# A change to a kernel

A Trainium2 kernel in raw Bass. Each change is traced through the code before it is run; then its result is given, and at the end why.

## The inputs

From the reference program:

~~~python
D_MODEL = 1024
BATCH = 1
SEQ = 256
DEPTH = 2
CTX_LEN = 256
GRID_W = 64
HEAD_DIM = 64
SSM_WIDTH = 512
SSM_GROUP = 16
SSM_GROUPS = SSM_WIDTH // SSM_GROUP
SSM_STATE = 64
DT_MIN = 0.001
DT_MAX = 0.1
GQA_HEADS = 8
GQA_KV_HEADS = 2
GQA_WIDTH = GQA_HEADS * HEAD_DIM
GQA_KV_WIDTH = GQA_KV_HEADS * HEAD_DIM
NA_HEADS = 8
NA_WIDTH = NA_HEADS * HEAD_DIM
NA_WIN_H = 8
NA_WIN_W = 16
Q_BLOCK = 128
ROPE_BASE = 10000.0
N_BRANCH = 3
IN_WIDTHS = (SSM_WIDTH, GQA_WIDTH, GQA_KV_WIDTH, GQA_KV_WIDTH, NA_WIDTH, NA_WIDTH, NA_WIDTH, N_BRANCH * D_MODEL)
IN_WIDTH = sum(IN_WIDTHS)
N_EXPERTS = 16
N_EXPERT_GROUPS = 4
EXPERTS_PER_GROUP = N_EXPERTS // N_EXPERT_GROUPS
TOP_K = 2
EXPERT_FF = 512
NORM_EPS = 1e-6
kernel_name = "hybrid_s5_gqa_natten_moe_dit"
~~~

The reference program's inputs, by name, type and shape:

~~~text
x: float32 [1, 256, 1024]
c: float32 [1, 1024]
ctx: float32 [1, 256, 1024]
c_ctx: float32 [1024]
w_mod: float32 [2, 1024, 6144]
b_mod: float32 [2, 6144]
norm1_g: float32 [2, 1024]
norm2_g: float32 [2, 1024]
w_in: float32 [2, 1024, 5888]
ssm_lam_re: float32 [2, 2, 32, 64]
ssm_lam_im: float32 [2, 2, 32, 64]
ssm_log_dt: float32 [2, 2, 32]
ssm_b_re: float32 [2, 2, 32, 64, 16]
ssm_b_im: float32 [2, 2, 32, 64, 16]
ssm_c_re: float32 [2, 2, 32, 16, 64]
ssm_c_im: float32 [2, 2, 32, 16, 64]
ssm_d: float32 [2, 512]
ssm_w_glu: float32 [2, 512, 512]
gqa_q_norm_g: float32 [2, 64]
gqa_k_norm_g: float32 [2, 64]
na_rpb: float32 [2, 8, 15, 31]
w_branch: float32 [2, 3, 512, 1024]
w_out: float32 [2, 1024, 1024]
router_w: float32 [1024, 16]
router_b: float32 [16]
moe_w_gate: float32 [2, 16, 1024, 512]
moe_w_up: float32 [2, 16, 1024, 512]
moe_w_down: float32 [2, 16, 512, 1024]
final_norm_g: float32 [1024]
~~~

## The kernel

This version passes the check below. Parts that the changes do not touch are left out, as marked.

~~~python
import math
from contextlib import ExitStack
import numpy as np
import concourse.bass as bass
from concourse import mybir
F32 = mybir.dt.float32
ALU = mybir.AluOpType
ACT = mybir.ActivationFunctionType
AX = mybir.AxisListType
P = 128
D = 1024
KD = D // P
# ... lines 13 to 29 left out
NQ = NGRP // GQ
# ... lines 31 to 70 left out
CON, N_CON = columns(("head_mean", P), ("rot", P), ("cos", LAT), ("sin", LAT), ("rw", KD * 32),
                     ("ident", P), ("model_mean", P), ("iota", BS), ("far_cols", GRID_W), ("rb", NEXP), ("fg", KD),
# ... lines 73 to 208 left out
def backbone(nc, xT, wpack, misc, ssm, dskip, rpb, const, outT):
    ctx = ExitStack()
    with ctx:
        def sb(name, shape):
            return ctx.enter_context(nc.sbuf_tensor(name, shape, F32))
        def sem(name):
            return ctx.enter_context(nc.semaphore(name))
# ... lines 216 to 219 left out
        sorted_in = nc.dram_tensor("sorted_in", [SORTED, D], F32, kind="Internal").ap()
        sorted_out = nc.dram_tensor("sorted_out", [SORTED, D], F32, kind="Internal").ap()
# ... lines 222 to 224 left out
        con = sb("con", [P, N_CON])
# ... lines 226 to 234 left out
        work = sb("work", [P, D])
# ... lines 236 to 304 left out
        in_and_out, a7 = cut(a7, [RINGED, D])
# ... lines 306 to 320 left out
        early_slots = a7 - RINGED * D // 2
        assert a7 <= third
        ht, a7 = cut(third + SLOT - NTOK // P * D, [NTOK // P, D])
        spare_rows = a7 - NTOK // P * D - D
        assert early_slots <= a7 - NTOK // P * D and a8 <= spare_rows and a7 - LAT // P * D <= third
# ... lines 326 to 333 left out
        soon_rows = [ring[:, RING - 2 + t // 2, t % 2 * D:(t % 2 + 1) * D] for t in range(NTOK // P)]
        late_rows = [twin[t][:, D:2 * D] for t in range(NTOK // P)]
        tile_ps = ctx.enter_context(nc.psum_tensor("tile_ps", [P, BANKS, 512], F32))
        turn_ps = ctx.enter_context(nc.psum_tensor("turn_ps", [P, 2, 512], F32))
        out_ps = ctx.enter_context(nc.psum_tensor("out_ps", [P, 2, 512], F32))
# ... lines 339 to 342 left out
        extra_slots = [[in_quarters(arena[:, spare_rows:spare_rows + D]), in_quarters(kv[:])],
                       [in_quarters(con[:, 0:D]), in_quarters(work[:])],
                       [in_quarters(roots[:]), h[:, KD // 2:, CTX:]]]
        place_rows, part_rows, place_diag, part_diag = (h[:, k:k + 2, CTX:] for k in range(0, KD, 2))
        sum_bank = [turn_ps[:, 0, :], turn_ps[:, 1, :], out_ps[:, 0, :], out_ps[:, 1, :]]
        gu_bank = [tile_ps[:, 0, 0:P], turn_ps[:, 0, 0:P]]
        hid_bank = [tile_ps[:, 2, 0:2 * BS1], turn_ps[:, 1, 0:2 * BS1]]
        rows_bank, y_bank = tile_ps[:, 1, 0:256], tile_ps[:, 3, 0:256]
        first_bank = [y_bank, tile_ps[:, 1, 256:512], out_ps[:, 0, 0:256], out_ps[:, 1, 0:256]]
# ... lines 352 to 357 left out
        dve_link, act_link, pool_link = sem("dve_link"), sem("act_link"), sem("pool_link")
# ... lines 359 to 363 left out
        z_full, z_free = sems("z_full", 2), sems("z_free", 2)
        y_full, y_free = sem("y_full"), sem("y_free")
# ... lines 366 to 399 left out
        def c(name):
            return con[:, CON[name]]
# ... lines 402 to 453 left out
        def _(sp):
            sp.dma_start(con[:], const_dram).then_inc(const_in, 16)
# ... lines 456 to 467 left out
            for l in range(LAYERS):
# ... lines 469 to 513 left out
                for n in range(N_EARLY[l], N_READY[l]):
                    load(rest_of[l][n], rest_in[n], first + n_static + 2 * RING + n)
                if N_READY[l] < RING:
                    sp.wait_ge(spread_out, 16 * n_spread[l])
                    sp.wait_ge(first_full, RINGED)
                    for n in range(N_READY[l], RING):
                        load(rest_of[l][n], rest_in[n], first + n_static + 2 * RING + n)
                sp.wait_ge(route_done, l + 1)
                sp.wait_ge(turns_done, l + 1)
                if l:
                    freed = None
                    for e in range(SHELVES, NEXP):
                        weights = weights_of(sp, e)
                        for n in range(RING):
                            i = e * RING + n
                            if i == FIFO - 1:
                                sp.wait_ge(spread_full, 2)
                            if i >= FIFO:
                                held, part = divmod(i - FIFO, RING)
                                if held != freed:
                                    freed, done = held, before(sp, held + 1)
                                if part < 4:
                                    sp.wait_ge(quarter_done[part], done)
                                elif part == 4:
                                    sp.wait_ge(down_full[l], done)
                            slot, arrived, _ = fifo(i)
                            if i % FIFO < SHELVES * RING:
                                load(slot, arrived, weights + (first + n_static + n))
                                continue
                            for half in range(2):
                                src = wpack[bass.ds(weights + (first + n_static + n), 1), :, half * D:(half + 1) * D]
                                sp.dma_start(slot[half], src.rearrange("a p (k n) -> (a p) k n", k=4)).then_inc(arrived, 16)
                    break
                for e in range(SHELVES, NEXP):
                    last = before(sp, e - 1 if e == NEXP - 1 else e - SHELVES + 1)
                    weights = weights_of(sp, e)
                    for n in range(RING):
                        if n == 0:
                            sp.wait_ge(gu_full[l], last * GU_STEPS[l])
                        if n == 4:
                            sp.wait_ge(down_full[l], last)
                        load(shelf_slots(l, e)[n], shelf_in(l, e, n)[0], weights + (first + n_static + n))
            for m in range(KD):
                sp.wait_ge(fin_done, m + 1)
                sp.dma_start(outT[m * P:(m + 1) * P, :], h[:, m, CTX:]).then_inc(stored, 16)
            sp.wait_ge(stored, 16 * KD)
        @block.tensor
        def _(pe):
            def mm(out, lhsT, rhs, start=True, stop=True):
                return nc.tensor.matmul(out, lhsT, rhs, start=start, stop=stop)
            def slot(l, name, parts=KD):
                n = AT[l][name]
                pe.wait_ge(slot_in[n % RING], 16 * (loads_before(l, n % RING) + n // RING + 1))
                return ring[:, n % RING, :].rearrange("p (k n) -> p k n", k=parts)
            def begin_job(job, ins, l=None):
                n = RELEASE[job[0] if l is None else l].get(job, 0)
                if n:
                    ins.then_inc(slot_used, n)
            def product(job, terms, out=None, begin=True, end=True):
                if begin:
                    wait_bank(pe, job)
                out = bank(job) if out is None else out
                for k, (lhsT, rhs) in enumerate(terms):
                    ins = mm(out, lhsT, rhs, k == 0, k == len(terms) - 1)
                    if k == 0 and begin:
                        begin_job(job, ins)
                if end:
                    full(job, ins)
            def mean_square(job, total, nn, c0):
                wait_bank(pe, job)
                for k in range(KD):
                    pe.wait_ge(sq_done, sq_before[nn] + k + 1)
                    g = k % 4
                    ins = mm(bank(job)[32 * g:32 * g + 32, c0:], c("thirty"), h[:, k, c0:], k < 4, k >= 4)
                    if k == 0 and job[0] < LAYERS:
                        begin_job(job, ins)
                full(job, ins)
                wait_bank(pe, total)
                wait_taken(pe, job)
                full(total, mm(bank(total)[:, c0:], c("model_mean"), qsq[:, c0:]))
# ... lines 594 to 599 stand in the diff
            def modulation(l, n, during):
                job = (l, "mr", n)
                wait_bank(pe, job)
                for half in range(2):
                    w = slot(during, ("mod", l, n, half), 4)
                    for k in range(4):
                        ins = mm(bank(job)[32 * k:32 * k + 32, :], csil[:, 4 * half + k, :], w[:, k, :],
                                 half == 0, half == 1)
                        if k == 0:
                            begin_job((*job, half), ins, during)
                full(job, ins)
            def modulation_columns(l, n):
                wait_taken(pe, (l, "mr", n))
                job = (l, "mc", n)
                wait_bank(pe, job)
                for t in range(4):
                    ins = mm(bank(job)[:, 2 * t:2 * t + 2], mrow[:, t * P:(t + 1) * P], c("rows"))
                full(job, ins)
            def projection(job, c0):
                l, kind, m = (*job, 0)[:3]
                if kind in ("qa", "qn", "kn"):
                    project(job, slot(l, (kind, m // 2)), m % 2, h, 0 if kind == "kn" else c0)
                elif kind == "ka":
                    project(job, slot(l, ("kv", 0)), 0, h, 0)
                elif kind == "va":
                    w = slot(l, ("kv", 0))
                    for t in range(NTOK // P):
                        product(job, [(h[:, k, t * P:(t + 1) * P], w[:, k, P:]) for k in range(KD)],
                                bank(job)[:, t * P:(t + 1) * P], t == 0, t == NTOK // P - 1)
                else:
                    for n in range(2):
                        w = slot(l, ("vn", n))
                        product(job, [(h[:, k, m * P:(m + 1) * P], w[:, k, :]) for k in range(KD)],
                                bank(job)[:, n * 256:(n + 1) * 256], n == 0, n == 1)
            def experts_on_chip(l):
                gu, hid_turned, y = tile_ps[:, 0, 0:256], tile_ps[:, 2, 0:4 * BS1], tile_ps[:, 3, 0:256]
                rows_out_of, rows_turned = tile_ps[:, 1, 0:256], tile_ps[:, 1, 256:512]
                group = lambda q: slice(q * BS1, (q + 1) * BS1)
                def arrived(e, n):
                    slot, here, loads = fifo(e * RING + n)
                    pe.wait_ge(here, loads)
                    if isinstance(slot, list):
                        return lambda k: slot[k // 4][:, k % 4]
                    v = slot if len(slot.shape) == 3 else slot.rearrange("p (k n) -> p k n", k=KD)
                    return lambda k: v[:, k]
                def pick_rows(r):
                    pe.wait_ge(hot_done, 2 + r + 1)
                    for t in range(2):
                        for q in range(4):
                            ins = mm(rows_out_of[group(q)], hot1[:, t, :], ht[:, t, q * 256:(q + 1) * 256], t == 0, t == 1)
                    ins.then_inc(row_full, 1)
                def turn_rows(r):
                    pe.wait_ge(hrow_ready[l], r + 1)
                    for h2 in range(2):
                        ins = nc.tensor.transpose(rows_turned[:, h2 * P:(h2 + 1) * P], hrow1[:, h2 * P:(h2 + 1) * P],
                                                  c("ident"))
                    ins.then_inc(turned_in[l], 1)
                def gate_up(e, r):
                    pe.wait_ge(hsT_done[l], r + 1)
                    for k in range(KD):
                        if k % 2 == 0:
                            w = arrived(e, k // 2)
                        for q in range(4):
                            ins = mm(gu[group(q)], hsT1[:, k % 2, group(k // 2)], w(k % 2 * 4 + q), k == 0, k == KD - 1)
                        if k % 2:
                            ins.then_inc(quarter_done[k // 2], 1)
                def turn_hidden(r):
                    pe.wait_ge(rows_built, 2)
                    pe.wait_ge(hid_done[l], r + 1)
                    for f in range(2):
                        ins = nc.tensor.transpose(hid_turned[:, f * 2 * BS1:(f + 1) * 2 * BS1],
                                                  hid1[:, f * P:(f + 1) * P], c("ident")[0:2 * BS1, 0:2 * BS1])
                    ins.then_inc(turned_hid[l], 1)
                def add_to_tokens(r, last=False):
                    pe.wait_ge(y_taken[l], r + 2)
                    pe.wait_ge(share_done, r + 2)
                    for h2 in range(2):
                        for q in range(4):
                            ins = mm(sum_bank[q][:, h2 * 256:(h2 + 1) * 256], ysb1[group(q), h2 * P:(h2 + 1) * P],
                                     share1[group(q)], False, last and h2 == 1)
                    ins.then_inc(sum_done, 1)
                def down(e, r):
                    slots = [arrived(e, 4 + half) for half in range(2)]
                    pe.wait_ge(hidT_done[l], r + 1)
                    for half in range(2):
                        for f in range(2):
                            for n in range(4):
                                ins = mm(y[group(n)], hidT1[:, f, group(half)], slots[half](4 * f + n),
# ... lines 688 to 693 left out
                for n, v in enumerate((place_diag, part_diag)):
                    pe.wait_ge(diag_done, n + 1)
                    mm(tile_ps[:, 2 + n, :], c("model_mean"), v).then_inc(spread_full, 1)
                now = 0
                for e in range(NEXP):
                    after = before(pe, e + 1)
                    with pe.Fori(now, after) as r:
                        gate_up(e, r)
                        turn_rows(r + 1)
                        add_to_tokens(r - 1)
                        turn_hidden(r)
                        pe.wait_ge(hsT_done[l], r + 2)
                        pick_rows(r + 2)
                        down(e, r)
                    now = after
                add_to_tokens(now - 1, True)
                job = (l + 1, "ms1")
                pe.wait_ge(hrow_ready[l], now + 2)
                pe.wait_ge(hsT_done[l], now + 1)
                wait_bank(pe, job)
                for k in range(KD):
                    pe.wait_ge(sq_done, sq_before[2 * l + 2] + k + 1)
                    ins = mm(bank(job)[:, CTX:], c("model_mean"), h[:, k, CTX:], k == 0, k == KD - 1)
                full(job, ins)
            pe.wait_ge(const_in, 48)
            pe.wait_ge(csil_done, 1)
            for l in range(LAYERS):
                c0 = 0 if l == 0 else CTX
                if l:
                    warm(5)
                else:
                    mean_square((0, "ms1"), (0, "ms1_sum"), 0, 0)
                    for n in range(MOD1):
                        modulation(0, n, 0)
                        modulation_columns(0, n)
                for m in range(KW):
                    if m == 0:
                        w = slot(l, ("u", 0))
                        wait_bank(pe, (l, "u", 0))
                        for k in range(KD):
                            pe.wait_ge(h_done, 2 * l * KD + k + 1)
                            if k % 2:
                                pe.wait_ge(h_odd, 2 * l * (KD // 2) + k // 2 + 1)
                            ins = mm(bank((l, "u", 0)), w[:, k, 0:P], h[:, k, :], k == 0, k == KD - 1)
                            if k == 0:
                                begin_job((l, "u", 0), ins)
                        full((l, "u", 0), ins)
                    else:
                        project((l, "u", m), slot(l, ("u", m // 2)), m % 2, h, 0)
                fill = projections(l)
                projection(fill[0], c0)
                for q in range(NQ + 1):
                    if q < NQ:
                        pe.wait_ge(wm_done, l * NQ + q + 1)
                        for r in range(2):
                            job = (l, "wt", q, r)
                            wait_bank(pe, job)
                            for g in range(GQ):
                                ins = nc.tensor.transpose(bank(job)[:, g * P:(g + 1) * P],
                                                          wm[:, r, g].rearrange("p h j -> p (h j)"), c("ident"))
                            full(job, ins)
                    if q:
                        o = q - 1
                        job = (l, "st", o)
                        wait_bank(pe, job)
                        for r in range(2):
                            wait_taken(pe, (l, "wt", o, r))
                        pe.wait_ge(ug_in, 16 * (l + 1))
                        for g in range(GQ):
                            for r in range(2):
                                ins = mm(bank(job)[:, (r * GQ + g) * NCH:(r * GQ + g + 1) * NCH], wt[:, r, g, :],
                                         ug[:, o * GQ + g, :])
                        full(job, ins)
                    if q < NQ - 1:
                        projection(fill[1 + q], c0)
                for job in fill[NQ:IN_LOOP]:
                    projection(job, c0)
                def late_modulation(q):
                    modulation_columns(l, MOD1 + q - 1)
                    for n in next_mod(l, q):
                        modulation(l + 1, n, l)
# ... lines 775 to 780 stand in the diff
                        if l * NQ + q:
                            for n in range(2):
                                pe.wait_ge(z_free[n], l * NQ + q)
                        for r in range(2):
                            for g in range(GQ):
                                at_q, at_g = (q % 2) * GQ + g, (r * NGRP + q * GQ + g) * GRP
                                for n, (d, lags) in enumerate(((lower, slice(0, STEP)), (upper, slice(1, NPOS)))):
                                    ins = mm(turn_ps[32 * g:32 * g + 32, n, 0:P], bb_on[d, at_g:at_g + 32],
                                             cp[d, r, at_q, lags].rearrange("p a b -> p (a b)"), r == 0, r == 1)
                                    if (g, r) == (GQ - 1, 1):
                                        ins.then_inc(z_full[n], 1)
                    if q == NQ:
                        late_modulation(q)
                    if q:
                        o = q - 1
# ... lines 796 to 801 stand in the diff
                            G = o * GQ + g
                            cols = slice(g * NCH, (g + 1) * NCH)
                            for d, to in ((lower, fwd), (upper, bwd)):
                                mm(to[:, cols], tm[d, o % 2, g, :], ug[d, G, :], True, False)
                            for r in range(2):
                                at_o = (o % 2) * GQ + g
                                co = [cp[d, r, at_o, lags].rearrange("p a b -> p (a b)")
                                      for d, lags in ((lower, slice(1, NPOS)), (upper, slice(0, STEP)))]
                                mm(fwd[:, cols], co[0], st[lower, 0:STEP, r, G].rearrange("p j b -> p b j"), False, r == 1)
                                back = st[upper, 0:STEP, r, G].rearrange("p j (a b) -> p a b j", a=2)[:, :, ::-1, ::-1]
                                ins = mm(bwd[:, cols], co[1], back, False, r == 1)
                        ins.then_inc(y_full, 1)
                    if 0 < q < NQ:
                        late_modulation(q)
                    if 0 < q <= KW + 1:
                        pe.wait_ge(qnorm_done, l * (KW + 1) + q)
                        v = qa[:, q - 1, CTX:] if q - 1 < KW else ka[:, CTX:]
                        product((l, "rope", q - 1), [(c("rot"), v)], bank((l, "rope", q - 1))[:, 0:LAT])
                    if q <= KW:
                        t = c0 if q < KW else 0
                        pe.wait_ge(qsq_done, l * (KW + 1) + q + 1)
                        product((l, "qk_ms", q), [(c("head_mean"), qsq[:, t:])], bank((l, "qk_ms", q))[:, t:])
                    for n in next_mod(l, q):
                        modulation_columns(l + 1, n)
                    for job in in_loop(fill, q):
                        projection(job, c0)
                    if q < NQ:
                        modulation(l, MOD1 + q, l)
                us = pairs[l]
                for taken in (y_free, *z_free):
                    pe.wait_ge(taken, (l + 1) * NQ)
                pe.wait_ge(rope_done, (l + 1) * (KW + 1))
                for m in range(KW):
                    for kind in ("qn", "kn", "vn"):
                        wait_taken(pe, (l, kind, m))
                for n in range(len(us) + LAG + 1):
                    if n < len(us):
                        br, i, q0, nk = us[n]
                        qq, kk = (qa[:, i], ka[:, :]) if br == 0 else (qn[:, i], kn[:, i])
                        for half in range(2):
                            wait_bank(pe, (l, "sc", n, half))
                        for half in range(2):
                            a = half * HD
                            full((l, "sc", n, half), mm(bank((l, "sc", n, half))[:, 0:nk],
                                                        qq[a:a + HD, q0:q0 + P], kk[a:a + HD, 0:nk]))
                    if LAG <= n < len(us) + LAG:
                        N, nk = n_before[l] + n - LAG, us[n - LAG][3]
                        for half in range(2):
                            if N:
                                pe.wait_ge(turn_free[half], N)
                            pe.wait_ge(prob_done, 2 * N + half + 1)
                            for t in range(nk // P):
                                ins = nc.tensor.transpose(turn_ps[:, half, t * P:(t + 1) * P],
                                                          probs[:, N % (LAG + 1), half, t * P:(t + 1) * P], c("ident"))
                            ins.then_inc(turn_full[half], 1)
                    if n > LAG:
                        N, (br, i, q0, nk) = n_before[l] + n - LAG - 1, us[n - LAG - 1]
                        O = (l * 2 + br) * KW + i
                        if q0 == c0 and O >= 2:
                            pe.wait_ge(out_free[O % 2], O // 2)
                        for half in range(2):
                            pe.wait_ge(turn_free[half], N + 1)
                        for t in range(nk // P):
                            for half in range(2):
                                a = half * HD
                                v = va[:, t, a:a + HD] if br == 0 else vn[:, t, i * P + a:i * P + a + HD]
                                ins = mm(out_ps[a:a + HD, O % 2, q0:q0 + P], v, pt[:, N % 2, half, t, :],
                                         t == 0, t == nk // P - 1)
                                if (q0, t) == (NTOK - P, nk // P - 1):
                                    ins.then_inc(out_full[O % 2], 1)
                for kind, *at in mix_order():
                    if kind == "glu":
                        m, = at
                        if m == 0:
                            pe.wait_ge(gelu_done, (l + 1) * KW)
                        project((l, "glu", m), slot(l, ("glu", 0), KW), m, z, c0)
                        continue
                    hf, b, m = at
                    project((l, "gate", hf, b, m), slot(l, ("gate", hf, b, m // 2)), m % 2, h, c0)
                    if hf + m == 0:
# ... lines 882 to 895 left out
                def add_squares(ks):
                    for k in ks:
                        pe.wait_ge(sq_done, sq_before[2 * l + 1] + k + 1)
                        ins = mm(bank(squared)[32 * (k % 4):32 * (k % 4) + 32, c0:], c("thirty"), h[:, k, c0:], k < 4, k >= 4)
# ... lines 900 to 902 left out
                def score(s):
                    for k in range(KD):
                        wait_taken(pe, (l, "wo", k))
                        ins = mm(bank(routed)[32 * (k % 4):32 * (k % 4) + 32, s * CTX:(s + 1) * CTX],
# ... lines 907 to 933 left out
                for t in tiles:
                    for n in range(2):
                        job = (l, "ht", t, n)
                        wait_bank(pe, job)
                        for k in range(4):
# ... lines 939 to 942 left out
                            ins = nc.tensor.transpose(bank(job)[:, k * P:(k + 1) * P],
                                                      h[:, 4 * n + k, t * P:(t + 1) * P], c("ident"))
# ... lines 945 to 953 left out
                mm(out, c("before"), pick, True, False)
                for n in range(len(tiles)):
                    after = blocks - 1 - n
                    ins = mm(out[:, (n + 1) * NEXP:], c("model_mean"), spread(pick[:, n], 1, after), False, n == len(tiles) - 1)
# ... lines 958 to 961 left out
                else:
                    pe.wait_ge(y_taken[l], 1)
                    for to in sum_bank:
                        mm(to, ysb1[:, 0:P], con[:, D:D + 512], True, False)
                for j in [(l, "rank")] + [(l, "ht", t, n) for t in tiles for n in range(2)]:
                    wait_taken(pe, j)
                if l:
                    mm(tile_ps[:, 0, :], c("ident"), con[:, D:D + 512])
# ... lines 970 to 974 left out
                def pick_rows(r):
                    pe.wait_ge(hot_done, r // 2 + 1)
                    marks = (hot, hot_next)[r // 2][:, :, r % 2 * BS1:(r % 2 + 1) * BS1]
                    for n in range(len(tiles)):
                        for q in range(4):
                            ins = mm(first_bank[r][group(q)], marks[:, n, :], ht[:, n, q * 256:(q + 1) * 256],
                                     n == 0, n == len(tiles) - 1)
                    ins.then_inc(first_full, 1)
                def turn_rows(r):
                    pe.wait_ge(hrow_ready[l], r + 1)
                    for h2 in range(2):
                        ins = nc.tensor.transpose(rows_bank[:, h2 * P:(h2 + 1) * P], hrow[:, h2 * P:(h2 + 1) * P],
                                                  c("ident"))
                    ins.then_inc(turned_in[l], 1)
                def turn_hidden(r, half):
# ... lines 990 to 992 left out
                    nc.tensor.transpose(hid_bank[half], hid[:, half], c("ident")[0:2 * BS1, 0:2 * BS1])\
# ... lines 994 to 998 left out
                def gate_up(e, r, half, ks):
                    wg, wu = (arrived(e, half * 2 + n) for n in range(2))
                    for k in ks:
                        for q, w in enumerate((wu, wu, wg, wg)):
                            if (half, k, q) == (1, KD - 1, 3):
                                pe.wait_ge(hid_done[l], r + 1)
                            ins = mm(gu_bank[half][group(q)], hsT[:, k % 2, group(k // 2)],
                                     w[:, k, q % 2 * P:(q % 2 + 1) * P], k == 0, k == KD - 1)
                    return ins
                def down(e, r, half):
                    wd = arrived(e, 4 + half)
                    pe.wait_ge(hidT_done[l], r * 2 + (half + 1))
                    for f in range(2):
                        for n in range(4):
                            ins = mm(y_bank[group(n)], hidT[:, half, group(f)], wd[:, f, n * 256:(n + 1) * 256],
# ... lines 1014 to 1037 left out
                def tile_mean_square(n):
                    t = slice(tiles[n] * P, (tiles[n] + 1) * P)
                    for k in range(KD):
                        pe.wait_ge(sq_done, sq_before[2 * l + 2] + n * KD + k + 1)
                        ins = mm(bank(job)[:, t], c("model_mean"), h[:, k, t], k == 0, k == KD - 1)
                    return ins
                wait_bank(pe, job)
                for n, t in enumerate(tiles):
# ... lines 1046 to 1049 left out
                    for k in range(KD):
                        ins = nc.tensor.transpose((turn_ps, out_ps)[n % 2][:, k // 4, k % 4 * P:(k % 4 + 1) * P],
                                                  late_rows[t][:, k * P:(k + 1) * P], c("ident"))
# ... lines 1053 to 1057 left out
        def _(act):
# ... lines 1059 to 1122 left out
            def experts_on_chip(l):
# ... lines 1124 to 1126 left out
                def on_diagonal(v, k):
                    for j in range(2):
                        for t in range(2):
                            ins = A(v[:, j, t * P:(t + 1) * P], c("ident"), ACT.Identity,
# ... lines 1131 to 1137 left out
                for n, v in enumerate((place_rows, part_rows)):
                    act.wait_ge(spread_full, n + 1)
                    nc.scalar.mul(v, tile_ps[:, 2 + n, :].rearrange("p (j n) -> p j n", j=2), float(D)).then_inc(rows_built, 1)
# ... lines 1141 to 1156 left out
            for l in range(LAYERS):
# ... lines 1158 to 1195 left out
                for q in range(NQ + 1):
                    if q < NQ:
# ... lines 1198 to 1200 left out
                        nc.scalar.copy(zs[:, (STEP - 1) * GRP:], turn_ps[:, 0, 0:P]).then_inc(z_free[0], 1)
# ... lines 1202 to 1223 left out
                for n in range(len(us) + LAG + 2):
# ... lines 1225 to 1234 left out
                    if LAG <= n < len(us) + LAG:
                        N, nk = n_before[l] + n - LAG, us[n - LAG][3]
                        act.wait_ge(turn_full[1], N + 1)
                        nc.scalar.copy(pt[:, N % 2, 1, 0:nk // P].rearrange("p t n -> p (t n)"), turn_ps[:, 1, 0:nk])\
                            .then_inc(turn_free[1], 1)
                    B = n - LAG - 2
                    if B >= 0 and us[B][2] == NTOK - P:
# ... lines 1242 to 1245 left out
                        nc.scalar.copy(bo[1 + br][:, i, c0:], out_ps[:, O % 2, c0:]).then_inc(out_free[O % 2], 1)
# ... lines 1247 to 1328 left out
        def _(dve):
# ... lines 1330 to 1421 left out
            def readout_rows(l, q):
                if q:
                    dve.wait_ge(tm_in, 16 * GQ * (l * NQ + q))
                back = turn_ps[:, 1, 0:P]
# ... lines 1426 to 1429 left out
                dve.wait_ge(z_free[0], n)
                TT(zs[:, mid], zs[:, mid], back[:, mid], ALU.add).then_inc(z_free[1], 1)
                dve.wait_ge(z_free[1], n)
# ... lines 1433 to 1495 left out
            def route(l, c0):
# ... lines 1497 to 1570 left out
                link(TS(n_rows, bank(job)[:, T * NEXP:(T + 1) * NEXP], float(D), (bs - 1) / 2, ALU.mult, ALU.add))
# ... lines 1572 to 1584 left out
                free(job, STT(R(3), ranks, float(D), spread(base, 1, T), ALU.mult, ALU.add))
# ... lines 1586 to 1671 left out
            for l in range(LAYERS):
# ... lines 1673 to 1719 left out
                for q in range(NQ + 1):
# ... lines 1721 to 1728 left out
                    if q:
# ... lines 1730 to 1732 left out
                        link(CP(v, out_ps[:, 1, 0:GQ * NCH]))
                        TT(v, v, out_ps[:, 0, 0:GQ * NCH], ALU.add).then_inc(y_free, 1)
# ... lines 1735 to 1751 left out
                for n in range(len(us) + LAG + 1):
# ... lines 1753 to 1770 left out
                    if LAG <= n < len(us) + LAG:
                        N, nk = n_before[l] + n - LAG, us[n - LAG][3]
                        dve.wait_ge(turn_full[0], N + 1)
                        CP(pt[:, N % 2, 0, 0:nk // P].rearrange("p t n -> p (t n)"), turn_ps[:, 0, 0:nk])\
# ... lines 1775 to 1812 left out
                free(job, TS(shifted, bank(job)[:, 0:2 * NEXP], float(D), None, ALU.mult))
# ... lines 1814 to 1830 left out
                STT(diag[:, t0:], spread(c("ident"), 1, T), float(D), spread(inverse, 2, P), ALU.mult, ALU.mult)\
# ... lines 1832 to 1879 left out
                def add_rows(n):
# ... lines 1881 to 1883 left out
                    for k in range(KD):
                        xt = x[:, k, t * P:(t + 1) * P]
                        STT(xt, (turn_ps, out_ps)[n % 2][:, k // 4, k % 4 * P:(k % 4 + 1) * P],
# ... lines 1887 to 1902 left out
        def _(pool):
# ... lines 1904 to 1915 left out
            for l in range(LAYERS):
# ... lines 1917 to 1946 left out
                if l == 0:
                    for v in (sorted_in, sorted_out):
                        pool.dma_start(v, wpack[0:SORTED * D // (P * SLOT)]
                                       .rearrange("n p (a d) -> (n p a) d", d=D)).then_inc(filled, 16)
# ... lines 1951 to 2016 left out
def constants(c, c_ctx, router_w, router_b, final_norm_g):
    out = np.zeros((P, N_CON), np.float32)
    out[:, CON["ident"]] = np.eye(P)
    out[:, CON["head_mean"]] = np.kron(np.eye(P // HD), np.full((HD, HD), 1 / HD))
    out[:, CON["model_mean"]] = 1 / D
# ... lines 2022 to 2044 left out
    ahead = [NEXP * D * (SHELVES - e) if e < SHELVES else NEXP - 1 - e for e in range(NEXP)]
# ... lines 2046 to 2055 left out
    out[:, CON["before"]] = np.triu(np.ones((P, P)), 1) / D
    return out
def pack_weights(w_mod, w_in, ssm_w_glu, w_branch, w_out, moe_w_gate, moe_w_up, moe_w_down):
# ... lines 2059 to 2070 left out
    for l in range(LAYERS):
# ... lines 2072 to 2075 left out
        gates = [by_col(w[:, 2816 + b * D:2816 + (b + 1) * D]) for b in range(3)]
# ... lines 2077 to 2090 left out
        for e in range(NEXP):
            g, u = by_col(moe_w_gate[l, e]), by_col(moe_w_up[l, e])
            d = moe_w_down[l, e].reshape(2, 2, P, D).transpose(0, 2, 1, 3).reshape(2, P, SLOT)
# ... lines 2094 to 2099 left out
def kernel(x, c, ctx, c_ctx, w_mod, b_mod, norm1_g, norm2_g, w_in,
# ... lines 2101 to 2135 left out
    args.append(nc.dram_tensor("outT", (D, LAT), F32, kind="ExternalOutput").ap())
# ... lines 2137 to 2139 left out
~~~

## The check

Each version is built for the chip and then run in the instruction-level simulator with its race detector on. The run must end, and the outputs must be finite and agree with the reference within bounds. A version can fail by a data race, a semaphore race, a deadlock, NaN or inf, wrong values, a read of memory that it has not written, or a refusal by the build. The simulator fills memory that was never written with NaN and refuses most reads of bytes that still belong to an earlier tile. The race detector takes semaphore waits and drains, with what follows from them, as order. Queue order serves between TensorE's matmuls and transposes, except in the row-tile case below; on another engine it does not order a compute instruction's write after an earlier compute instruction's read, whatever the distance. It also counts as data races, when nothing orders them, two engines on one PSUM bank and 32-partition quadrant, reads included; two matmuls from different row tiles of one tiling mode into one bank and quadrant; and two Pool instructions in which different Q7 cores both read or both write the same 16 partitions, the cores being counted from each operand's start partition. A wait on an engine's compute instruction covers its earlier compute instructions. Most reads of SBUF or PSUM bytes last written under another tensor's name are refused, padding included.

## Change 1, to the kernel above

~~~diff
--- before.py
+++ after.py
@@ -594,6 +594,9 @@
             def warm(n):
                 for _ in range(n):
                     mm(out_ps[:, 0, :], c("ident"), con[:, D:D + 512])
+            def beside_sums(n):
+                for i in range(n):
+                    mm(out_ps[:, i % 2, 256:512], c("ident"), con[:, D:D + 256])
             def project(job, w, m, src, c0):
                 product(job, [(w[:, k, m * P:(m + 1) * P], src[:, k, c0 - NTOK:]) for k in range(w.shape[1])],
                         bank(job)[:, c0:])
@@ -775,6 +778,8 @@
                 lower, upper = slice(0, NST), slice(NST, P)
                 for q in range(NQ + 1):
                     if q < NQ:
+                        if l and q > 1:
+                            beside_sums(3 if q % 2 else 1)
                         pe.wait_ge(cp_done, l * NQ + q + 1)
                         if q in SHARED:
                             pe.wait_ge(cp_other, l * len(SHARED) + SHARED.index(q) + 1)
@@ -796,6 +801,8 @@
                         fwd, bwd = out_ps[:, 0, :], out_ps[:, 1, :]
                         if l * NQ + o:
                             pe.wait_ge(y_free, l * NQ + o)
+                        if l and q > 4:
+                            beside_sums(8 if q == NQ - 1 else 3 if q % 2 else 0)
                         pe.wait_ge(tm_in, 16 * GQ * (l * NQ + o + 1))
                         pe.wait_ge(carried, l * NQ + o + 1)
                         for g in range(GQ):
~~~

### Trace

1. Hunks in order.
 - Hunk 1 adds `beside_sums(n)`: matmuls of `c("ident")` with `con[:, D:D + 256]` into `out_ps[:, i % 2, 256:512]`, start and stop both set. No semaphore.
 - Hunk 2 calls it with 3 (odd q) or 1 (even q) when `l and q > 1`, inside `if q < NQ`, before the `cp_done` wait.
 - Hunk 3 calls it with 8, 3 or 0 when `l and q > 4`, after the `y_free` wait and before `tm_in` and `carried`.

2. Sizes. The readout holds four 32-row groups (`turn_ps[32 * g:...]`, `(g, r) == (GQ - 1, 1)`), which fits GQ = 4, NQ = 8. A lag block of STEP × GRP fills P = 128 with GRP = 16, so STEP = 8. With NTOK = 512 that gives NCH = 64 and GQ·NCH = 256. The sums `out_ps[:, 0/1, 0:256]` and the dummies at 256:512 share banks but no columns.

3. Operand legality. The stationary operand is [128,128], the moving one [128,256], the output 256 fp32 within one 2 KiB bank. All start at partition 0 and span the full array, so no row-tile split arises among the dummies themselves. Legal.

4. Is `con[:, D:D + 256]` written first? `pe.wait_ge(const_in, 48)` precedes every layer, and `warm(5)` at l = 1 already reads the wider `con[:, D:D + 512]`. The extra slots take only `con[:, 0:D]`. The bytes exist under the name `con`, and the product stays finite.

5. Can `start=True` damage a sum? The Trainium skill's PSUM page says such a matmul clears the written-bits of the whole bank in its quadrants, columns outside its output included. Trip l = 1, q = 5: hunk 3 runs 3 dummies before `for g in range(GQ)`. Then g = 0 issues `tm` with start True and two accumulating terms; no dummy falls between. Hunk 2 at q = 6 comes after the `y_full` instruction of q = 5, when all groups have had their last term. TensorE matmuls complete in program order. Data in 0:256 is only flag-cleared, so the sums stay readable.

6. Do stale dummy columns get consumed? VectorE reads `out_ps[:, 1, 0:GQ * NCH]` and `out_ps[:, 0, 0:GQ * NCH]`, both below 256. Attention later writes `out_ps[a:a + HD, O % 2, q0:q0 + P]` beginning with `t == 0` as start, so 256:512 is overwritten before ScalarE copies it.

7. Hunk 3 against VectorE's reads. At l = 1, q = 7, o = 6: `pe.wait_ge(y_free, 14)`. The increment sits on `TT(v, v, out_ps[:, 0, ...])`, after the copy from bank 1. Count 14 means eight reads in layer 0 and o = 0..5 in layer 1 are complete. The 8 dummies are therefore ordered after every earlier read, and the next read waits for the new `y_full`. Bank sharing is closed here by `y_free`.

8. Hunk 2 against the same reads. Top of q = 2, l = 1: one dummy goes to bank 0. The last sums were o = 0, finished in q = 1 with `y_full`; VectorE may then read bank 1 and bank 0. The wait for `y_free` ≥ 9 comes later in q = 2, so it does not protect the dummy. Different columns do not help: same bank and quadrant is a conflict. An order must come from waits met between `y_full` in q − 1 and the top of q.

9. Those waits: `late_modulation(q - 1)` runs for `0 < q - 1 < NQ`, hence for every trip 1 to 6, which precedes each dummy trip 2 to 7. It does `wait_taken(pe, (l, "mr", n))` and a `wait_bank`. Trips up to 5 also wait `qnorm_done`, and up to 4 `qsq_done`. If the row copy of "mr" is a VectorE instruction issued after its sums read in the same trip, the wait covers the read, and all six dummy trips are ordered. If ScalarE takes it, or VectorE takes it earlier, the trip q = 7 is the weakest: no `rope` or `qk_ms` wait stands in trip 6.

10. The deciding lines, VectorE's 1735 to 1751 and ScalarE's 1202 to 1223, are left out. Printed lines neither show nor exclude that order.

11. Deadlock and semaphores. Neither hunk waits or increments, and TensorE work with no waits always finishes, so counts and progress stand.

12. Weighing. Hunks 1 and 3 close. The riskiest access is the hunk 2 write to `out_ps` before `y_free`; the closest printed guard is `wait_taken(pe, (l, "mr", n))`, present in every preceding trip, with its engine unseen. The forecast is a pass with real doubt, and a PSUM bank race is the alternative.

Verdict before the run: it passes the check (chance of passing: 56 in 100).

### Result

The version failed with a data race.

~~~text
PsumBankConflict: PSUM bank conflict (core 0): PE WRITE(out_ps) and the earlier DVE READ(out_ps) both use PSUM bank 6, partitions 0-31, and nothing orders them: the earlier instruction is DVE instruction #1429 and engine PE is only synchronized with DVE instructions through #1416.
Prior Instruction I-14311 : DVE TensorTensor wait:S[dve_link]>=506 out=[dt.float32@arena_set+3168:[[18944, 128], [1, 256]]] in=[dt.float32@arena_set+3168:[[18944, 128], [1, 256]], dt.float32@out_ps_set:[[1024, 128], [1, 256]]] op=AluOpType.add  update:S[y_free]++1
Current Instruction I-7776 :  PE Matmult out=[dt.float32@out_ps_set+256:[[1024, 128], [1, 256]]] in=[dt.float32@con_set+1024:[[1676, 128], [1, 256]], dt.float32@con_set+1024:[[1676, 128], [1, 128]]] start_tensor_calc=True stop_tensor_calc=True tile_size=(128, 128) tile_position=(0, 0) 
~~~

## Trying a fix

Step 8 found it: in hunk 2 PE's I-7776 writes `out_ps` bank 6 while DVE's I-14311 (#1429) reads its sums; step 9's guards reach only #1416. The dummies need the trip's later count, `l * NQ + q - 1` on `y_free`, before them; hunk 3 already has it.

~~~diff
--- before.py
+++ after.py
@@ -780,4 +780,5 @@
                     if q < NQ:
                         if l and q > 1:
+                            pe.wait_ge(y_free, l * NQ + q - 1)
                             beside_sums(3 if q % 2 else 1)
                         pe.wait_ge(cp_done, l * NQ + q + 1)
~~~

I-14311 itself raises `y_free`, so the wait covers it and the copy from the other bank. At the top of trip q, o = 0 to q - 2 have been issued, so the count is reachable unless left-out VectorE lines need this trip's products before reading the previous sums. That deadlock is unlikely. A hidden conflict between full-array dummies and half-array sums is a smaller doubt. Chance of passing: 88 in 100.

The patched version passed the check.

The run confirms that the added wait closes the conflict; the patched version was not run on a chip. It cures the fault. It gives up the overlap of hunk 2's dummies with the sums read; calling them below the trip's later `y_free` wait would also serve. The message gives PE's synchronization as a whole and names no wait: step 9's guards reach no further than #1416, but whether one of them reaches it is not shown. Hunk 3 was not tested alone.

## Why change 1 failed

The rule, stated by the check and by the Trainium skill's PSUM page, goes by bank and quadrant, so disjoint columns give no cover. Before change 1, `y_free` stood ahead of every write of the sums in this loop except trip q = 1's in layer 0, which has no earlier sums read to wait for.

A run on a chip could go wrong: that page reports `PSUM_COLLISION` and wrong read data when the two accesses overlap in time. Whether they overlap there was not run.

The trace in hindsight. Step 8 found the right pair and the missing wait. Step 9 then leaned on `late_modulation`, assuming that `wait_taken(pe, (l, "mr", n))` might cover VectorE's sums read, and step 12 turned that possibility into a forecast of a pass.

The printed code does not show that cover, and the lines that take the job and place the sums read among VectorE's other work are left out. `late_modulation(q)` handles job `MOD1 + q - 1`, and `modulation(l, MOD1 + q, l)` issued that job at the end of the trip before. Its product was therefore issued before this trip's `y_full`, so nothing printed makes its taking follow the sums read. The signal made for that read is `y_free`, incremented by the add itself, and in the failing version its wait came after the dummies. The synchronization reached stopped 13 VectorE instructions short.

Step 7 was right on the other call: 14 is `l * NQ + o` for l = 1, o = 6. The patched version still writes dummies into `out_ps` there, behind that wait.

To carry over. When filler matmuls are added to a PSUM bank and quadrant that another engine reads, check that a wait that covers the read, such as one on the reader's own release semaphore, stands before them, even for disjoint columns. A wait on some other job covers the read only if that job's signal is shown to come after it.
